# A change to a kernel

A Trainium2 kernel in raw Bass. Each change is traced through the code before it is run; then its result is given, and at the end why.

## The inputs

From the reference program:

~~~python
D_MODEL = 1024
BATCH = 1
SEQ = 1024
DEPTH = 2
N_MEM = 256
EPS = 1e-6
MLA_HEADS = 8
MLA_NOPE = 64
MLA_ROPE = 32
MLA_V = 64
MLA_Q_RANK = 256
MLA_KV_RANK = 128
ROPE_THETA = 10000.0
Q_BLOCK = 128
SSM_HEADS = 4
SSM_HEADDIM = 64
SSM_INNER = SSM_HEADS * SSM_HEADDIM
SSM_GROUPS = 2
SSM_STATE = 64
SSM_CONV = 4
SSM_CHUNK = 128
SSM_XBC = SSM_INNER + 2 * SSM_GROUPS * SSM_STATE
LRU_WIDTH = 256
LRU_BLOCKS = 4
LRU_BLOCK = LRU_WIDTH // LRU_BLOCKS
LRU_CONV = 4
LRU_C = 8.0
MEM_HEADS = 4
MEM_HEAD_DIM = D_MODEL // MEM_HEADS
D_FF = 4 * D_MODEL
MLA_OUT = MLA_HEADS * MLA_V
MIX_WIDTH = MLA_OUT + SSM_INNER + LRU_WIDTH
IN_SPLITS = (
    MLA_Q_RANK,
    MLA_KV_RANK,
    MLA_ROPE,
    SSM_INNER,
    SSM_INNER,
    SSM_GROUPS * SSM_STATE,
    SSM_GROUPS * SSM_STATE,
    SSM_HEADS,
    LRU_WIDTH,
    LRU_WIDTH,
)
D_IN_PROJ = sum(IN_SPLITS)
kernel_name = "hymba_mla_ssd_rglru_trunk"
~~~

The reference program's inputs, by name, type and shape:

~~~text
x: float32 [1, 1024, 1024]
mem: float32 [1, 256, 1024]
positions: int32 [1, 1024]
mix_norm_g: float32 [2, 1024]
w_in: float32 [2, 1024, 1700]
mla_q_norm_g: float32 [2, 256]
mla_kv_norm_g: float32 [2, 128]
mla_w_uq: float32 [2, 256, 768]
mla_w_ukv: float32 [2, 128, 1024]
mla_out_g: float32 [2, 512]
ssm_conv_w: float32 [2, 4, 512]
ssm_conv_b: float32 [2, 512]
ssm_dt_bias: float32 [2, 4]
ssm_a_log: float32 [2, 4]
ssm_d: float32 [2, 4]
ssm_norm_g: float32 [2, 256]
lru_conv_w: float32 [2, 4, 256]
lru_conv_b: float32 [2, 256]
lru_w_a: float32 [2, 4, 64, 64]
lru_b_a: float32 [2, 4, 64]
lru_w_i: float32 [2, 4, 64, 64]
lru_b_i: float32 [2, 4, 64]
lru_lambda: float32 [2, 256]
lru_out_g: float32 [2, 256]
w_out: float32 [2, 1024, 1024]
xattn_norm_g: float32 [2, 1024]
mem_norm_g: float32 [2, 1024]
w_mq: float32 [2, 1024, 1024]
w_mk: float32 [2, 1024, 1024]
w_mv: float32 [2, 1024, 1024]
w_mo: float32 [2, 1024, 1024]
mlp_norm_g: float32 [2, 1024]
w_mlp1: float32 [2, 1024, 4096]
w_mlp2: float32 [2, 4096, 1024]
final_norm_g: float32 [1024]
~~~

## The kernel

This version passes the check below. Parts that the changes do not touch are left out, as marked.

~~~python
from contextlib import ExitStack
import numpy as np
import concourse.bass as bass
from concourse import mybir
F32 = mybir.dt.float32
F32R = mybir.dt.float32r
I32 = mybir.dt.int32
BF16 = mybir.dt.bfloat16
ALU = mybir.AluOpType
ACT = mybir.ActivationFunctionType
AX = mybir.AxisListType
P = 128
DEPTH = 2
T = 1024
HT = 512
NBLK = T // P
# ... lines 17 to 20 left out
HEADS, NOPE, ROPE, DV = 8, 64, 32, 64
DQ = NOPE + ROPE
QR, KVR = 256, 128
SH, SP_, SN, SG = 4, 64, 64, 2
SI = SH * SP_
LW = 256
# ... lines 27 to 30 left out
TILE = 1024
# ... lines 32 to 34 left out
T_CQ, T_CKV, T_MISC, T_XR, T_GT, T_Z, T_XS, T_B, T_C = 0, 2, 3, 4, 6, 8, 10, 12, 13
N_IN = 14
N_TILES = N_IN + 5 * DC + NFB * 8
R_IN = 0
R_OUT = N_IN // 2
# ... lines 40 to 42 left out
U_IN, U_OUT = R_IN, R_OUT
# ... lines 44 to 95 left out
        self.eng, self.sem, self.n = eng, sem, 0
# ... lines 97 to 103 left out
def trunk(nc, xT, memT, posb, ropec, small, final_g, wt, wv, wh, lruw, outT):
    ctx = ExitStack()
    base = 16512
    K = 1024
    def at(name, offset, shape, dt=F32):
        return nc.alloc_sbuf_tensor_at(name, shape, dt, offset=base + offset, align_bytes=4)
    def sem(name):
        return ctx.enter_context(nc.semaphore(name))
    with ctx:
        A, B, RAW = 32 * K, 96 * K, 160 * K
        SPL = RAW + 8 * K
        G1 = SPL + 16 * K
        G2 = G1 + 12 * K
        CST = G2 + 8256
        x = at("x", 0, [P, DC, T])
        hA = at("hA", A, [P, 2, DC, T], F32R)
# ... lines 120 to 122 left out
        kT = [[at(f"kT{c}{h}", A + (16 + 8 * c + 4 * h) * K, [P, T]) for h in range(2)] for c in range(2)]
        y_mla = at("y_mla", A + 32 * K, [P, 4, T])
        v_tok = at("v_tok", A + 48 * K, [P, NBLK, HEADS * DV])
        z_s = at("z_s", B, [P, 2, T])
        xbc = at("xbc", B + 8 * K, [P, 4, T])
        xs_s, b_s, c_s = xbc[:, 0:2, :], xbc[:, 2, :], xbc[:, 3, :]
        xr_s = at("xr_s", B + 24 * K, [P, 2, T])
        gt_s = at("gt_s", B + 32 * K, [P, 2, T])
        cq_s = at("cq_s", B + 40 * K, [P, 2, T])
        ckv_s = at("ckv_s", B + 48 * K, [P, T])
        prob = at("prob", B + 24 * K, [P, 2, T])
        wv_s = at("wv_s", B + 52 * K, [P, HEADS * DV])
# ... lines 135 to 141 stand in the diff
        xv = at("xv", B + 40 * K, [P, 2, D])
        memg = at("memg", B + 48 * K, [P, 2, DC, NMEM], F32R)
        xpT = at("xpT", B + 48 * K, [P, 8, HT])
# ... lines 145 to 152 left out
        ss = at("ss", G1, [P, T])
        rs = at("rs", G1 + 4 * K, [P, T])
        sq = at("sq", G1 + 8 * K, [P, T])
        aU = at("aU", G1, [P, SH, P])
        EL = at("EL", G1 + 2 * K, [P, SH, P])
        EA = at("EA", G1 + 4 * K, [P, SH, P])
        xd = at("xd", G1 + 6 * K, [P, SH, SP_])
        xdd = at("xdd", G1 + 7 * K, [P, SH, SP_])
        sw = at("sw", G1 + 8 * K, [P, SG, 2, P])
# ... lines 162 to 169 stand in the diff
        tri_le = at("tri_le", CST + 512, [P, P])
        tri_gt = at("tri_gt", CST + 1024, [P, P])
        root3 = at("root3", CST + 1536, [P, 3 * NBLK])
        rcol3 = at("rcol3", CST + 1632, [P, 3 * NBLK])
        state = at("state", CST + 2048, [P, 2, SP_])
        sm = at("sm", CST + 2560, [P, NSM])
        o = CST + 2560 + 4 * NSM
        dtt = at("dtt", o, [P, NBLK, SH])
        att = at("att", o + 128, [P, NBLK, SH])
        ones = at("ones", o + 256, [P, 1])
        c8 = at("c8", o + 260, [P, 2, 2])
        root = at("root", o + 276, [P, 8])
        rcol = at("rcol", o + 308, [P, 8])
# ... lines 183 to 186 left out
        aneg = at("aneg", o + 468, [P, SH])
        spt = at("spt", o + 484, [P, 2, 2])
        epsc = at("epsc", o + 500, [P, 1])
# ... lines 190 to 192 left out
        ps = ctx.enter_context(nc.psum_tensor("ps", [P, 8, HT], F32))
        def banks(b, n=2):
            return ps[:, b:b + n, :].rearrange("p b t -> p (b t)")
        rope_d = nc.dram_tensor("rope_tables", [P, T], F32, kind="Internal").ap()
        memn_d = nc.dram_tensor("memory_normed", [P, DC, NMEM], F32, kind="Internal").ap()
        ld_m, ld_p, ld_x, cst, pv, pa, pm, pst, p_sum, p_mm = (
# ... lines 199 to 286 left out
        ld_small, ld_wv, ld_lru, ld_rope, ld_mem = (
# ... lines 288 to 290 left out
        raw_free = [sem(f"raw_free{i}") for i in range(2)]
        w_ready = [sem(f"w_ready{i}") for i in range(2)]
        t_ready = [sem(f"t_ready{i}") for i in range(2)]
        t_free = [sem(f"t_free{i}") for i in range(2)]
        chv, cha = sem("chain_v"), sem("chain_a")
        h_hi, h_lo = sem("h_hi"), sem("h_lo")
        sum_ready, col_ready, root_ready, rcol_ready, bc_ready, bc_done = (
            sem(n) for n in ("sum_ready", "col_ready", "root_ready", "rcol_ready", "bc_ready", "bc_done"))
        sq_ready, sq_used = sem("sq_ready"), sem("sq_used")
        sp_a, sp_v = sem("softplus_a"), sem("softplus_v")
        act_done = sem("act_done")
        conv_done = sem("conv_done")
        gate_ps, gate_done, lru_a, lru_v, lru_xr = (sem(n) for n in ("gate_ps", "gate_done", "lru_a", "lru_v", "lru_xr"))
# ... lines 304 to 310 stand in the diff
        m_aU, m_cz, m_ce, m_sw, m_xd, m_st, m_z = (
            sem(n) for n in ("m_aU", "m_cz", "m_ce", "m_sw", "m_xd", "m_st", "m_z"))
        mix_sum, mix_col, mix_root, mix_rcol, mix_bc, mix_n, mix_hi, mix_lo = (
            sem(n) for n in ("mix_sum", "mix_col", "mix_root", "mix_rcol", "mix_bc", "mix_n", "mix_hi", "mix_lo"))
        mg_v, mg_hi, mg_lo = sem("mg_v"), sem("mg_hi"), sem("mg_lo")
        x_done, xq_done, xk_done, mv_done = (sem(n) for n in ("x_done", "xq_done", "xk_done", "mv_done"))
        xs_ps, xs_max, xs_exp, xp_n, xpt_ps, xpt_sb, xo_ps, xo_hi, xo_lo = (
            sem(n) for n in ("xs_ps", "xs_max", "xs_exp", "xp_n", "xpt_ps", "xpt_sb", "xo_ps", "xo_hi", "xo_lo"))
        hm_t, hm_sq, hm_hi, hm_lo, hm_used = (sem(n) for n in ("hm_t", "hm_sq", "hm_hi", "hm_lo", "hm_used"))
        last_sem = sem("layer_last")
        SCALE = 1.0 / float(np.sqrt(DQ))
        XSCALE = 1.0 / float(np.sqrt(XD))
        N_MIX, N_CQ, N_CKV, N_LRU, N_XA, N_MLP = range(6)
        def g(name, i=0, n=1):
            return sm[:, SM[name] + i:SM[name] + i + n]
# ... lines 326 to 328 left out
        with nc.Fori(0, DEPTH) as layer:
            with nc.Block() as block:
                @block.sync
                def _(sp):
                    sp.dma_start(sm[:, :], small[layer, :, :]).then_inc(ld_small, 16)
                    def load_pair(i, tile):
                        for s in range(2):
                            sp.wait_ge(raw_free[s], i + 1)
                            sp.dma_start(raw[:, s, :], wt[layer, tile + s, :, :]).then_inc(raw_ready[s], 16)
# ... lines 338 to 343 stand in the diff
                        pair_w = wh[layer, 2 * c:2 * c + 2, :, :].rearrange("h p c -> p h c")
                        sp.dma_start(wh_s[c % 2][:, 0:4 * P].rearrange("p (h c) -> p h c", h=2),
                                     pair_w[:, :, 0:2 * P]).then_inc(ld_wh[c % 2], 16)
# ... lines 347 to 357 stand in the diff
                                sp.wait_ge(t_ready[s], R_OUT)
                        elif c == 2:
                            sp.wait_ge(ip_ps, 6)
                        else:
                            sp.wait_ge(side_ps, SIDE_NO["K", 3] + 1)
                        load_heads(c)
                    sp.wait_ge(o_ps, 2 * PAIRS * 2)
                    load_pair(R_OUT, 2 * R_OUT)
                    sp.wait_ge(mix_col, 1)
                    sp.dma_start(mem_s[:, :, :], memn_d).then_inc(ld_mem, 16)
# ... lines 368 to 375 left out
                def _(pool):
# ... lines 377 to 414 left out
                    def gate_z(h):
                        pool.wait_ge(m_st, h + 1)
                        cols = slice(h * P, (h + 1) * P)
                        pool.tensor_tensor(z_s[:, :, cols], z_s[:, :, cols], xs_s[:, :, cols], ALU.mult).then_inc(m_z, 1)
                    def y_square(hf):
                        c, cols = hf // 2, slice((hf % 2) * HT, (hf % 2 + 1) * HT)
                        pool.wait_ge(y_done, hf + 1)
                        if hf < 2:
                            pool.tensor_tensor(acc[:, cols], y_mla[:, c, cols], y_mla[:, c, cols], ALU.mult).then_inc(y_acc, 1)
                            return
                        pool.wait_ge(y_acc, hf)
                        pool.tensor_tensor(ysq[:, :], y_mla[:, c, cols], y_mla[:, c, cols], ALU.mult).then_inc(y_sq, 1)
                        pool.wait_ge(y_sq, hf - 1)
                        pool.tensor_tensor(acc[:, cols], acc[:, cols], ysq[:, :], ALU.add).then_inc(y_acc, 1)
                    for s in range(2):
# ... lines 430 to 439 stand in the diff
                            y_square(2 * c - 1)
                        if c < PAIRS - 1:
                            rope_add(2 * c + 2)
# ... lines 443 to 476 left out
                def _(pe):
                    def tile3(s, buf, rhs, nk=DC, col=0, width=TILE // DC, cols=T, hooks=None, order=None, part_of=None):
                        w_hi = wsp[:, s, 0, :].rearrange("p (k m) -> p k m", m=width)
                        w_lo = wsp[:, s, 1, :].rearrange("p (k m) -> p k m", m=width)
                        n = min(cols, HT)
                        last = None
                        for at_k, k in list(enumerate(order or range(nk)))[part_of or slice(None)]:
                            if hooks:
                                hooks(at_k)
                            for w, part in ((w_hi, 0), (w_hi, 1), (w_lo, 0)):
                                for half in range(cols // n):
                                    last = pe.matmul(ps[:, 2 * buf + half, 0:n], w[:, k, col:col + P],
                                                     rhs(part, k, half * n, n),
                                                     start=(at_k == 0 and w is w_hi and part == 0),
                                                     stop=(at_k == nk - 1 and w is w_lo))
                        return last
                    def pair(r, u, rhs, cols=T, hooks=None, order=None):
                        for s in range(2):
                            pe.wait_ge(w_ready[s], r * 2 + 2)
                            pe.wait_ge(t_free[s], u + 1)
# ... lines 497 to 514 stand in the diff
                            pe.wait_ge(bc_done, N_CKV + 1)
                            pe.wait_ge(ld_lru, 16)
                        for gate in range(2):
                            if ch:
                                pe.wait_ge(gate_done, gate + 1)
                            for half in range(2):
                                last = pe.matmul(ps[:, 4 + 2 * gate + half, :], lw_s[:, gate, ch, :],
                                                 xr_s[:, ch, half * HT:(half + 1) * HT], start=True, stop=True)
                            last.then_inc(gate_ps, 1)
# ... lines 524 to 555 stand in the diff
                            last = pe.matmul(ps[:, bank, :], w[:, k, :], cq_s[:, k, half * HT:(half + 1) * HT],
                                             start=(k == 0), stop=(k == 1))
                        return last
# ... lines 559 to 571 stand in the diff
                            pe.wait_ge(side_a, act_reads(no - 1))
                            pe.wait_ge(side_v, dve_reads(no - 1))
                        aUf = aU[:, :, :].rearrange("p h t -> p (h t)")
                        if kind == "Q":
                            pe.wait_ge(ld_wh[(i // 4) % 2], (i // 8) * 32 + 32)
                            project_q(i // 2, i % 2, 7).then_inc(side_ps, 1)
                        elif kind == "K":
                            project_k(i // 2, i % 2, 7).then_inc(side_ps, 1)
# ... lines 580 to 617 left out
                    def scores(n):
                        c, i, hh = unit(n)
                        q, k = qT[c % 2][hh], kT[c % 2][hh]
                        for j in range(0, i + 1, 4):
                            w = min(4, i + 1 - j) * P
                            dst = ps[:, 2 * (n % 2) + j // 4, 0:w]
# ... lines 624 to 641 left out
                    def outputs(g):
# ... lines 643 to 646 left out
                        for j in range(2 * part + 2):
                            skip = P if j == 2 * part + 1 else 0
                            for hh in range(2):
                                h = 2 * c + hh
                                last = pe.matmul(ps[hh * DV:(hh + 1) * DV, 6, (part % 2) * 2 * P + skip:(part % 2 + 1) * 2 * P],
                                                 v_tok[:, j, h * DV:(h + 1) * DV], probT[hh][:, j, skip:2 * P],
                                                 start=(j == 0), stop=(j == 2 * part + 1))
                        last.then_inc(o_ps, 1)
# ... lines 655 to 663 stand in the diff
                            pe.wait_ge(q_rope, 2 * c + 2)
                    qk_ready(0)
# ... lines 666 to 806 left out
                    with pe.Fori(0, NFB) as b:
# ... lines 808 to 812 left out
                        for j in range(4):
                            s = j % 2
                            pe.wait_ge(w_ready[s], (b * 4 + 2 + j // 2 + R_MLP) * 2 + 2)
                            if j == 0:
# ... lines 817 to 820 left out
                                for m in range(2):
                                    tile3(s, m, of(hm), nk=4, col=m * P, width=2 * P, part_of=slice(3, 4),
                                          hooks=hidden_ready if m == 0 else None).then_inc(t_ready[m], 1)
                                continue
                            for m in range(2):
                                pe.wait_ge(t_free[m], b * 6 + 2 + j + U_MLP + 1)
                                tile3(s, m, of(hm), nk=4, col=m * P, width=2 * P).then_inc(t_ready[m], 1)
                        pe.sem_inc(hm_used, 1)
                @block.scalar
                def _(act):
                    link = Chain(act, cha)
                    def softplus_a(i, v, e, l):
                        act.wait_ge(sp_v, 2 * i + 1)
# ... lines 834 to 861 stand in the diff
                    def lru_act(ch):
                        for gate in range(2):
                            act.wait_ge(gate_ps, 2 * ch + gate + 1)
                            if gate == 0 and ch:
                                act.wait_ge(lru_v, 2 * ch)
                            act.activation(lr[:, gate, :], banks(4 + 2 * gate), ACT.Sigmoid,
                                           bias=g(("b_a", "b_i")[gate], ch)).then_inc(gate_done, 1)
                        act.wait_ge(gate_done, 2 * ch + 2)
# ... lines 870 to 891 stand in the diff
                            ins = act.activation(kT[c % 2][hh][0:NOPE, cols], ps[hh * NOPE:(hh + 1) * NOPE, bank, :], ACT.Copy)
                            if hh or done is ip_a:
                                ins.then_inc(done, 1)
                    def keep_q(head, half, bank, done):
                        cols = slice(half * HT, (half + 1) * HT)
                        act.activation(qT[(head // 2) % 2][head % 2][0:NOPE, cols], ps[0:NOPE, bank, :], ACT.Copy,
                                       scale=SCALE).then_inc(done, 1)
# ... lines 899 to 910 stand in the diff
                        if n >= 2:
                            act.wait_ge(pt_ps, chunks_before(n - 1))
                        act.activation(prob[:, n % 2, 0:w], banks(2 * (n % 2))[:, 0:w], ACT.Exp,
                                       bias=stat(nmx, n), accum_out=stat(esum, n)).then_inc(s_exp, 1)
# ... lines 915 to 934 left out
                    def keep_probs_T(n):
                        i, hh = unit(n)[1:]
# ... lines 937 to 962 left out
                    act.activation(root3[:, 0:2 * NBLK], ps[:, 7, 0:2 * NBLK], ACT.Sqrt, bias=epsc[:, 0:1],
                                   scale=1.0 / (SI // SG))
                    act.activation(root3[:, 2 * NBLK:], ps[:, 7, 2 * NBLK:3 * NBLK], ACT.Sqrt, bias=epsc[:, 0:1],
                                   scale=1.0 / (HEADS * DV)).then_inc(mix_root, 1)
# ... lines 967 to 972 left out
                    def residual_act(i, u, hdst, gain, done):
                        for s in range(2):
                            m = i * 2 + s
                            act.wait_ge(t_free[s], i + u + 2)
                            act.activation(hdst[:, 0, m, :],
                                           x[:, m, :], ACT.Copy,
                                           scale=g(gain, m)).then_inc(h_hi, 1)
# ... lines 980 to 1033 left out
                def _(dve):
                    link = Chain(dve, chv)
                    for s in range(2):
                        dve.sem_inc(t_free[s], 1)
                    dve.sem_inc(hm_used, 1)
                    def softplus_v(i, out, v, e, l):
                        dve.wait_ge(sp_a, i + 1)
                        n = out.shape[-1]
                        u, w = (sq[:, 128:128 + n], sq[:, 192:192 + n])
                        link(dve.tensor_scalar(u, e, 1.0, None, ALU.add))
                        link(dve.tensor_scalar(w, u, -1.0, None, ALU.add))
                        link(dve.tensor_tensor(w, e, w, ALU.subtract))
                        link(dve.reciprocal(u, u))
                        link(dve.tensor_tensor(w, w, u, ALU.mult))
# ... lines 1048 to 1056 stand in the diff
                        dve.scalar_tensor_tensor(hA[:, 1, k, :], x[:, k, :], g("mix_g", k),
                                                 hA[:, 0, k, :].bitcast(F32), ALU.mult, ALU.subtract).then_inc(h_lo, 1)
# ... lines 1059 to 1065 stand in the diff
                    dve.sem_inc(sp_v, 1)
                    softplus_v(0, c8[:, 0, :], spt[:, 0, :], spt[:, 1, :], c8[:, 0, :])
                    link(dve.tensor_scalar(c8[:, 0, :], c8[:, 0, :], 8.0, None, ALU.mult))
                    link(dve.tensor_scalar(c8[:, 1, :], c8[:, 0, :], -1.0, None, ALU.mult))
                    dve.sem_inc(sp_v, 1)
                    dve.tensor_scalar(aneg[:, :], aneg[:, :], -1.0, None, ALU.mult)
# ... lines 1072 to 1081 stand in the diff
                        link(dve.tensor_scalar(out, stage[:, 3:3 + T], w[3], b, ALU.mult, ALU.add))
                        for k in (2, 1, 0):
                            ins = dve.scalar_tensor_tensor(out, stage[:, k:k + T], w[k], out, ALU.mult, ALU.add)
                            if k:
# ... lines 1086 to 1122 stand in the diff
                        link(dve.tensor_tensor(i_, i_, d_, ALU.mult))
                        link(dve.tensor_tensor_scan(d_, a_, i_, 0.0, ALU.mult, ALU.add))
                        dve.wait_ge(act_done, ch + 1)
                        link(dve.tensor_tensor(gt_s[:, ch, :], gt_s[:, ch, :], d_, ALU.mult))
                        dve.sem_inc(lru_v, 1)
                    lru_dve(0)
                    for ch in range(2):
                        take(T_Z + ch, z_s[:, ch, :])
                    lru_dve(1)
                    link(dve.tensor_tensor(sq[:, :], gt_s[:, 0, :], gt_s[:, 0, :], ALU.mult))
# ... lines 1133 to 1176 stand in the diff
                        dve.tensor_reduce(stat(nmx, n), banks(2 * (n % 2))[:, 0:w], AX.X, ALU.max, negate=True).then_inc(s_max, 1)
                    def recip_sums(hf):
                        dve.wait_ge(s_exp, 8 * hf + 8)
                        dve.reciprocal(rinv[:, :, :], esum[:, :, 4 * (hf % 2):4 * (hf % 2) + 4]).then_inc(r_inv, 1)
                    def keep_y(hf):
                        cols = slice((hf % 2) * HT, (hf % 2 + 1) * HT)
                        dve.wait_ge(o_ps, 2 * hf + 2)
                        dve.wait_ge(side_a, act_reads(SIDE_NO["RB", hf]))
                        dve.tensor_tensor(y_mla[:, hf // 2, cols], ps[:, 6, :], rbs[:, :], ALU.mult).then_inc(y_done, 1)
                    def side_dve(kind, h):
# ... lines 1187 to 1207 left out
                        else:
# ... lines 1209 to 1215 left out
                            for gr in range(SG):
                                cols = slice(h * P, (h + 1) * P)
                                ins = dve.scalar_tensor_tensor(xs_s[:, gr, cols], xs_s[:, gr, cols], g("d_skip", gr),
                                                               ps[:, 7, gr * P:(gr + 1) * P], ALU.mult, ALU.add)
                            ins.then_inc(m_st, 1)
                            dve.wait_ge(m_st, h + 1)
# ... lines 1222 to 1228 stand in the diff
                            link.restart()
                        if n + 1 < UNITS:
                            row_max(n + 1)
                        if n and n % NBLK == 0:
# ... lines 1233 to 1476 left out
~~~

## The check

Each version is built for the chip and then run in the instruction-level simulator with its race detector on. The run must end, and the outputs must be finite and agree with the reference within bounds. A version can fail by a data race, a semaphore race, a deadlock, NaN or inf, wrong values, a read of memory that it has not written, or a refusal by the build. The simulator fills memory that was never written with NaN and refuses most reads of bytes that still belong to an earlier tile.

## Change 1, to the kernel above

~~~diff
--- before.py
+++ after.py
@@ -135,7 +135,6 @@
         ysq = at("ysq", B + 52 * K, [P, HT])
         wh0 = at("wh0", B + 54 * K, [P, 2 * WH])
         q_tmp = at("q_tmp", B + 54 * K + 2560, [P, T])
-        rbs = at("rbs", B + 58 * K + 2560, [P, HT])
         lr = at("lr", B + 8 * K, [P, 4, T])
         xq = at("xq", B, [P, DC, T])
         xk = at("xk", B + 32 * K, [P, DC, NMEM])
@@ -162,8 +161,9 @@
         ce = at("ce", G1 + 10 * K, [P, SG, 2, P])
         stage = at("stage", G2, [P, T + 8])
         lw_s = at("lw_s", G2 + 4160, [P, 2, 2, P])
-        cs = at("cs", G2, [P, T])
-        acc = at("acc", G2 + 4 * K, [P, T])
+        cs = [at("cs0", G2 + 6208, [P, HT]), at("cs1", B + 60 * K + 512, [P, HT])]
+        acc = at("acc", G2, [P, T])
+        rbs = at("rbs", G2 + 4160, [P, HT])
         mem_s = at("mem_s", G2, [P, DC, NMEM])
         xprob = at("xprob", G2, [P, 2, XH, NMEM])
         ident = at("ident", CST, [P, P])
@@ -304,7 +304,7 @@
         dt_ps, prep = sem("dt_ps"), sem("prep")
         v_ps, v_done = sem("v_ps"), sem("v_done")
         ip_ps, ip_a, ip_v = sem("first_qk_ps"), sem("first_qk_act"), sem("first_qk_dve")
-        q_rope, k_rope = sem("q_rope"), sem("k_rope")
+        q_rope, k_rope, k_rot = sem("q_rope"), sem("k_rope"), sem("k_rot")
         side_ps, side_a, side_v = sem("side_ps"), sem("side_act"), sem("side_dve")
         s_ps, s_max, s_exp, pt_ps, pt_sb, o_ps = (sem(n) for n in ("s_ps", "s_max", "s_exp", "pt_ps", "pt_sb", "o_ps"))
         r_inv, y_done, y_sq, y_acc = sem("r_inv"), sem("y_done"), sem("y_sq"), sem("y_acc")
@@ -338,6 +338,11 @@
                     load_pair(0, 0)
                     sp.dma_start(lw_s[:, :, :, :], lruw[layer, :, :, :, :]).then_inc(ld_lru, 16)
                     sp.dma_start(wv_s[:, :], wv[layer, :, :]).then_inc(ld_wv, 16)
+                    sp.wait_ge(pst, 32)
+                    for half in range(2):
+                        tokens = slice(half * HT, (half + 1) * HT)
+                        sp.dma_start(cs[half][NOPE:DQ, :], rope_d[0:ROPE, tokens]).then_inc(ld_rope, 16)
+                        sp.dma_start(cs[half][DQ:P, :], rope_d[DQ:P, tokens]).then_inc(ld_rope, 16)
                     with sp.Fori(1, R_OUT) as i:
                         load_pair(i, 2 * i)
                     def load_heads(c):
@@ -347,11 +352,6 @@
                         sp.dma_start(wh_s[c % 2][:, 4 * P:2 * WH].rearrange("p (h c) -> p h c", h=2),
                                      pair_w[:, :, 2 * P:WH]).then_inc(ld_wh[c % 2], 16)
                     load_heads(0)
-                    sp.wait_ge(conv_done, 6)
-                    sp.wait_ge(gate_done, 4)
-                    sp.wait_ge(pst, 32)
-                    sp.dma_start(cs[NOPE:DQ, :], rope_d[0:ROPE, :]).then_inc(ld_rope, 16)
-                    sp.dma_start(cs[DQ:P, :], rope_d[DQ:P, :]).then_inc(ld_rope, 16)
                     for c in range(1, PAIRS):
                         if c == 1:
                             for s in range(2):
@@ -430,10 +430,11 @@
                         pool.wait_ge(t_ready[s], R_OUT)
                     pool.memset(cz[:, :, :], 0.0).then_inc(m_cz, 1)
                     pool.wait_ge(m_cz, 1)
-                    pool.wait_ge(prep, 2)
-                    pool.wait_ge(act_done, 8)
                     rope_add(0)
                     rope_add(1)
+                    pool.wait_ge(prep, 1)
+                    pool.wait_ge(k_rope, 4)
+                    pool.wait_ge(act_done, 8)
                     ssd_inputs(0)
                     for c in range(PAIRS):
                         if c:
@@ -497,18 +498,22 @@
                             tile3(s, s, rhs, cols=cols, hooks=hooks if s == 0 else None, order=order).then_inc(t_ready[s], 1)
                     def of(h):
                         return lambda part, k, c, n: h[:, part, k, c:c + n]
-                    def stats(i, src):
+                    def sum_cols(i, src, bank=7):
                         pe.wait_ge(sum_ready, i + 1)
-                        if i:
-                            pe.wait_ge(bc_done, i)
                         for b in range(NBLK):
-                            last = pe.matmul(ps[:, 7, b:b + 1], src[:, b * P:(b + 1) * P], ones[:, 0:1], start=True, stop=True)
+                            last = pe.matmul(ps[:, bank, b:b + 1], src[:, b * P:(b + 1) * P], ones[:, 0:1],
+                                             start=True, stop=True)
                         last.then_inc(col_ready, 1)
+                    def spread(i, bank=4, cols=rcol):
                         pe.wait_ge(rcol_ready, i + 1)
                         for b in range(NBLK):
-                            last = pe.matmul(ps[:, 4 + b // 4, (b % 4) * P:(b % 4 + 1) * P],
-                                             rcol[:, b:b + 1].to_broadcast([P, P]), ident[:, :], start=True, stop=True)
+                            last = pe.matmul(ps[:, bank + b // 4, (b % 4) * P:(b % 4 + 1) * P],
+                                             cols[:, b:b + 1].to_broadcast([P, P]), ident[:, :], start=True, stop=True)
                         last.then_inc(bc_ready, 1)
+                    def stats(i, src):
+                        pe.wait_ge(bc_done, i)
+                        sum_cols(i, src)
+                        spread(i)
                     def lru_gates(ch):
                         pe.wait_ge(lru_xr, ch + 1)
                         if ch == 0:
@@ -524,32 +529,47 @@
                     def chunk_ready(k):
                         pe.wait_ge(h_hi, k + 1)
                         pe.wait_ge(h_lo, k + 1)
+                    def halves(n, buf, between, free=None):
+                        s, u = n % 2, n // 2
+                        pe.wait_ge(w_ready[s], u * 2 + 2)
+                        if buf < 2:
+                            pe.wait_ge(t_free[s], u + 1)
+                        tile3(s, buf, of(hA), part_of=slice(0, 4))
+                        between()
+                        tile3(s, buf, of(hA), part_of=slice(4, 8)).then_inc(t_ready[s], 1)
+                    def whole(n):
+                        s, u = n % 2, n // 2
+                        pe.wait_ge(w_ready[s], u * 2 + 2)
+                        pe.wait_ge(t_free[s], u + 1)
+                        tile3(s, s, of(hA)).then_inc(t_ready[s], 1)
                     pair(0, U_IN, of(hA), hooks=chunk_ready)
-                    stats(N_MIX, ss)
-                    with pe.Fori(1, 3) as i:
-                        pair(i, i, of(hA))
-                    stats(N_CQ, sq)
-                    stats(N_CKV, lr[:, 1, :])
-                    pair(3, 3, of(hA))
+                    sum_cols(N_MIX, ss)
+                    halves(T_CKV, 2, lambda: spread(N_MIX, bank=6))
+                    whole(T_MISC)
+                    whole(T_XR)
+                    whole(T_XR + 1)
+                    whole(T_GT)
+                    pe.wait_ge(bc_done, N_MIX + 1)
+                    sum_cols(N_CQ, sq)
+                    sum_cols(N_CKV, lr[:, 1, :], bank=6)
+                    def spread_ranks():
+                        spread(N_CQ)
+                        spread(N_CKV, bank=6, cols=rcol3)
+                    pe.wait_ge(t_free[0], T_CKV // 2 + 2)
+                    halves(T_GT + 1, 1, spread_ranks)
                     lru_gates(0)
-                    pair(4, 4, of(hA))
+                    whole(T_Z)
+                    whole(T_Z + 1)
                     lru_gates(1)
-                    pair(5, 5, of(hA))
+                    whole(T_XS)
+                    whole(T_XS + 1)
                     pe.wait_ge(gate_done, 4)
                     for b in range(NBLK):
                         last = pe.transpose(ps[:, 6, b * 32:(b + 1) * 32], ss[0:32, b * P:(b + 1) * P], ident[0:32, 0:32])
                     last.then_inc(dt_ps, 1)
-                    stats(N_LRU, sq)
-                    pair(6, 6, of(hA))
-                    pe.wait_ge(prep, 1)
-                    pe.wait_ge(ld_wv, 16)
-                    pe.wait_ge(t_free[0], U_OUT + 1)
-                    pe.wait_ge(t_free[1], U_OUT + 1)
-                    for b in range(NBLK):
-                        if b == 6:
-                            pe.wait_ge(sp_v, 3)
-                        pe.matmul(ps[:, b, :], ckv_s[:, b * P:(b + 1) * P], wv_s[:, :],
-                                  start=True, stop=True).then_inc(v_ps, 1)
+                    sum_cols(N_LRU, sq)
+                    halves(T_B, 0, lambda: spread(N_LRU))
+                    whole(T_C)
                     def project_q(head, half, bank):
                         w = wh_s[(head // 2) % 2][:, (head % 2) * 2 * P:(head % 2 + 1) * 2 * P].rearrange("p (k c) -> p k c", k=2)
                         for k in range(2):
@@ -559,13 +579,26 @@
                     def project_k(c, half, bank):
                         return pe.matmul(ps[:, bank, :], wh_s[c % 2][:, 4 * P:2 * WH], ckv_s[:, half * HT:(half + 1) * HT],
                                          start=True, stop=True)
+                    pe.wait_ge(bc_done, N_LRU + 1)
                     pe.wait_ge(ld_wh[0], 32)
                     for n in range(6):
-                        pe.wait_ge(v_done, n + 1)
                         if n < 2:
-                            project_k(0, n, n).then_inc(ip_ps, 1)
-                        else:
-                            project_q((n - 2) // 2, n % 2, n).then_inc(ip_ps, 1)
+                            project_k(0, n, 4 + n).then_inc(ip_ps, 1)
+                            continue
+                        if n == 2:
+                            pe.wait_ge(sp_v, 3)
+                        elif n == 4:
+                            pe.wait_ge(t_free[0], U_OUT + 1)
+                        project_q((n - 2) // 2, n % 2, (4 + n) % 8).then_inc(ip_ps, 1)
+                    pe.wait_ge(ld_wv, 16)
+                    pe.wait_ge(t_free[1], U_OUT + 1)
+                    for b in range(NBLK):
+                        if b >= 2:
+                            pe.wait_ge(ip_a, (2, 4, 5, 6, 7, 8)[b - 2])
+                        if b >= 4:
+                            pe.wait_ge(ip_v, b - 3)
+                        pe.matmul(ps[:, (b + 2) % 8, :], ckv_s[:, b * P:(b + 1) * P], wv_s[:, :],
+                                  start=True, stop=True).then_inc(v_ps, 1)
                     def side(kind, i):
                         no = SIDE_NO[kind, i]
                         if no:
@@ -655,9 +688,10 @@
                     def qk_ready(n):
                         c = unit(n)[0]
                         if n == 0:
-                            pe.wait_ge(ip_a, 8)
-                            pe.wait_ge(ip_v, 4)
+                            pe.wait_ge(v_done, NBLK)
                             pe.wait_ge(k_rope, 4)
+                            pe.wait_ge(q_rope, 1)
+                        elif n == 1:
                             pe.wait_ge(q_rope, 2)
                         elif n % (2 * NBLK) == 0:
                             pe.wait_ge(side_a, act_reads(SIDE_NO["K", 2 * c + 1]))
@@ -834,28 +868,27 @@
                         link(act.activation(e, v, ACT.Abs))
                         link(act.activation(e, e, ACT.Exp, scale=-1.0))
                         act.activation(l, e, ACT.Ln, bias=ones[:, 0:1]).then_inc(sp_a, 1)
-                    def root_of(i, width):
+                    def root_of(i, width, out=root[:, :], bank=7):
                         act.wait_ge(col_ready, i + 1)
-                        act.activation(root[:, :], ps[:, 7, 0:8], ACT.Sqrt, bias=epsc[:, 0:1], scale=1.0 / width)\
+                        act.activation(out, ps[:, bank, 0:NBLK], ACT.Sqrt, bias=epsc[:, 0:1], scale=1.0 / width)\
                             .then_inc(root_ready, 1)
-                    def keep_rstd(i):
+                    def keep_rstd(i, bank=4):
                         act.wait_ge(bc_ready, i + 1)
-                        act.activation(rs[:, :], banks(4), ACT.Copy).then_inc(bc_done, 1)
+                        act.activation(rs[:, :], banks(bank), ACT.Copy).then_inc(bc_done, 1)
                     act.wait_ge(ld_small, 16)
                     act.wait_ge(ld_x, 16)
                     for k in range(DC):
                         act.activation(hA[:, 0, k, :], x[:, k, :], ACT.Copy, scale=g("mix_g", k)).then_inc(h_hi, 1)
                     for k in range(DC):
-                        if k >= 1:
-                            act.wait_ge(sq_used, k)
-                        act.activation(sq[:, :], x[:, k, :], ACT.Square).then_inc(sq_ready, 1)
+                        if k >= 2:
+                            act.wait_ge(sq_used, k - 1)
+                        act.activation((sq, rs)[k % 2][:, :], x[:, k, :], ACT.Square).then_inc(sq_ready, 1)
                     link(act.activation(aneg[:, :], g("a_log", 0, SH), ACT.Exp))
                     softplus_a(0, spt[:, 0, :], spt[:, 1, :], c8[:, 0, :])
                     root_of(N_MIX, D)
-                    keep_rstd(N_MIX)
+                    keep_rstd(N_MIX, bank=6)
                     root_of(N_CQ, QR)
-                    root_of(N_CKV, KVR)
-                    act.wait_ge(pst, 32)
+                    root_of(N_CKV, KVR, out=root3[:, 0:NBLK], bank=6)
                     for ch in range(2):
                         act.wait_ge(t_free[ch], 3 + 2)
                         act.activation(gt_s[:, ch, :], gt_s[:, ch, :], ACT.Gelu_apprx_tanh).then_inc(act_done, 1)
@@ -870,22 +903,21 @@
                         link(act.activation(lr[:, 2, :], lr[:, 0, :], ACT.Exp, scale=c8[:, 1, ch:ch + 1]))
                         act.activation(lr[:, 0, :], lr[:, 0, :], ACT.Tanh, scale=c8[:, 0, ch:ch + 1]).then_inc(lru_a, 1)
                         act.wait_ge(lru_v, 2 * ch + 1)
-                        act.activation(lr[:, 3, :], lr[:, 3, :], ACT.Sqrt, scale=2.0).then_inc(lru_a, 1)
+                        act.activation(lr[:, 3, :], lr[:, 3, :], ACT.Sqrt).then_inc(lru_a, 1)
                     lru_act(0)
                     for ch in range(2):
                         act.wait_ge(t_free[ch], 4 + 2)
                         act.activation(z_s[:, ch, :], z_s[:, ch, :], ACT.Silu).then_inc(act_done, 1)
                     lru_act(1)
-                    for j, dst in enumerate((xs_s[:, 0, :], xs_s[:, 1, :], b_s[:, :], c_s[:, :])):
-                        if j == 0:
-                            root_of(N_LRU, LW)
-                        elif j == 1:
-                            softplus_a(1, sq[:, 0:32], sq[:, 32:64], sq[:, 64:96])
+                    def smooth(j):
+                        dst = (xs_s[:, 0, :], xs_s[:, 1, :], b_s[:, :], c_s[:, :])[j]
                         act.wait_ge(conv_done, 3 + j)
                         act.activation(dst, dst, ACT.Silu).then_inc(act_done, 1)
-                    for b in range(NBLK):
-                        act.wait_ge(v_ps, b + 1)
-                        act.activation(v_tok[:, b, :], ps[:, b, :], ACT.Copy).then_inc(v_done, 1)
+                    root_of(N_LRU, LW)
+                    smooth(0)
+                    softplus_a(1, sq[:, 0:32], sq[:, 32:64], sq[:, 64:96])
+                    smooth(1)
+                    smooth(2)
                     def keep_k(c, half, bank, done):
                         cols = slice(half * HT, (half + 1) * HT)
                         for hh in range(2):
@@ -899,12 +931,17 @@
                     for n in range(6):
                         act.wait_ge(ip_ps, n + 1)
                         if n < 2:
-                            keep_k(0, n, n, ip_a)
+                            keep_k(0, n, 4 + n, ip_a)
                         else:
-                            keep_q((n - 2) // 2, n % 2, n, ip_a)
-                    act.wait_ge(prep, 2)
-                    for c, hh in ((0, 1), (1, 0), (1, 1)):
-                        act.activation(kT[c][hh][NOPE:DQ, :], kT[0][0][NOPE:DQ, :], ACT.Copy).then_inc(k_rope, 1)
+                            keep_q((n - 2) // 2, n % 2, (4 + n) % 8, ip_a)
+                        if n == 1:
+                            act.wait_ge(k_rot, 1)
+                            for hh in range(2):
+                                act.activation(kT[0][hh][NOPE:DQ, :], ss[NOPE:DQ, :], ACT.Copy).then_inc(k_rope, 1)
+                    smooth(3)
+                    for b in range(NBLK):
+                        act.wait_ge(v_ps, b + 1)
+                        act.activation(v_tok[:, b, :], ps[:, (b + 2) % 8, :], ACT.Copy).then_inc(v_done, 1)
                     def probs(n):
                         w = (unit(n)[1] + 1) * P
                         act.wait_ge(s_max, n + 1)
@@ -1048,9 +1085,9 @@
                         link(dve.tensor_tensor(w, w, l, ALU.add))
                         link(dve.scalar_tensor_tensor(out, v, 0.0, w, ALU.max, ALU.add))
                         return out
-                    def rcol_of(i):
+                    def rcol_of(i, out=rcol[:, :], of=root[:, :]):
                         dve.wait_ge(root_ready, i + 1)
-                        dve.reciprocal(rcol[:, :], root[:, :]).then_inc(rcol_ready, 1)
+                        dve.reciprocal(out, of).then_inc(rcol_ready, 1)
                     dve.wait_ge(ld_small, 16)
                     for k in range(DC):
                         dve.wait_ge(h_hi, k + 1)
@@ -1059,7 +1096,7 @@
                     link(dve.memset(ss[:, :], 0.0))
                     for k in range(DC):
                         dve.wait_ge(sq_ready, k + 1)
-                        dve.tensor_tensor(ss[:, :], ss[:, :], sq[:, :], ALU.add).then_inc(sq_used, 1)
+                        dve.tensor_tensor(ss[:, :], ss[:, :], (sq, rs)[k % 2][:, :], ALU.add).then_inc(sq_used, 1)
                         dve.wait_ge(sq_used, k + 1)
                     dve.sem_inc(sum_ready, 1)
                     link(dve.tensor_scalar(spt[:, 0, :], g("lam", 0, 2), -1.0, None, ALU.mult))
@@ -1072,10 +1109,11 @@
                     link(dve.memset(stage[:, 0:3], 0.0))
                     rcol_of(N_MIX)
                     dve.wait_ge(bc_done, N_MIX + 1)
-                    def take(t, out):
+                    def take(t, out, buf=None):
                         s, u = t % 2, t // 2
                         dve.wait_ge(t_ready[s], u + 1)
-                        dve.tensor_tensor(out, banks(2 * s), rs[:, :], ALU.mult).then_inc(t_free[s], 1)
+                        dve.tensor_tensor(out, banks(2 * (s if buf is None else buf)), rs[:, :], ALU.mult)\
+                            .then_inc(t_free[s], 1)
                         dve.wait_ge(t_free[s], u + 2)
                     def conv(t, out, w, b):
                         take(t, stage[:, 3:3 + T])
@@ -1086,37 +1124,44 @@
                                 link(ins)
                         link(ins)
                         dve.sem_inc(conv_done, 1)
-                    dve.wait_ge(pst, 32)
+                    take(T_CQ + 1, cq_s[:, 1, :])
                     take(T_CQ, cq_s[:, 0, :])
-                    take(T_CQ + 1, cq_s[:, 1, :])
                     link(dve.tensor_tensor(sq[:, :], cq_s[:, 0, :], cq_s[:, 0, :], ALU.mult))
                     link(dve.tensor_tensor(lr[:, 0, :], cq_s[:, 1, :], cq_s[:, 1, :], ALU.mult))
                     link(dve.tensor_tensor(sq[:, :], sq[:, :], lr[:, 0, :], ALU.add))
                     dve.sem_inc(sum_ready, 1)
-                    take(T_CKV, ckv_s[:, :])
+                    take(T_CKV, ckv_s[:, :], buf=2)
                     link(dve.tensor_tensor(lr[:, 1, :], ckv_s[:, :], ckv_s[:, :], ALU.mult))
                     dve.sem_inc(sum_ready, 1)
                     take(T_MISC, ss[:, :])
+                    dve.wait_ge(ld_rope, 64)
+                    for half in range(2):
+                        tokens = slice(half * HT, (half + 1) * HT)
+                        dve.tensor_tensor(ss[NOPE:DQ, tokens], ss[NOPE:DQ, tokens], cs[half][NOPE:DQ, :], ALU.mult)
+                        link(dve.tensor_tensor(q_tmp[NOPE:DQ, tokens], ss[DQ:P, tokens], cs[half][DQ:P, :], ALU.mult))
+                    for half in range(2):
+                        dve.tensor_scalar(cs[half][NOPE:P, :], cs[half][NOPE:P, :], SCALE, None, ALU.mult)
+                    link(dve.tensor_tensor(ss[NOPE:DQ, :], ss[NOPE:DQ, :], q_tmp[NOPE:DQ, :], ALU.add))
+                    dve.sem_inc(k_rot, 1)
                     for ch in range(2):
                         conv(T_XR + ch, xr_s[:, ch, :], [g("lru_cw", 4 * ch + k) for k in range(4)], g("lru_cb", ch))
                         dve.sem_inc(lru_xr, 1)
+                    take(T_GT, gt_s[:, 0, :])
                     rcol_of(N_CQ)
+                    rcol_of(N_CKV, out=rcol3[:, 0:NBLK], of=root3[:, 0:NBLK])
                     dve.wait_ge(bc_ready, N_CQ + 1)
                     for k in range(2):
                         last = dve.scalar_tensor_tensor(cq_s[:, k, :], cq_s[:, k, :], g("q_g", k), banks(4), ALU.mult, ALU.mult)
                     last.then_inc(bc_done, 1)
-                    rcol_of(N_CKV)
                     dve.wait_ge(bc_ready, N_CKV + 1)
-                    dve.scalar_tensor_tensor(ckv_s[:, :], ckv_s[:, :], g("kv_g"), banks(4), ALU.mult, ALU.mult)\
+                    dve.scalar_tensor_tensor(ckv_s[:, :], ckv_s[:, :], g("kv_g"), banks(6), ALU.mult, ALU.mult)\
                         .then_inc(bc_done, 1)
-                    for ch in range(2):
-                        take(T_GT + ch, gt_s[:, ch, :])
+                    take(T_GT + 1, gt_s[:, 1, :])
                     def lru_dve(ch):
                         r_, i_, a_, d_ = (lr[:, j, :] for j in range(4))
                         dve.wait_ge(lru_a, 2 * ch + 1)
-                        link(dve.tensor_scalar(d_, r_, 1.0, None, ALU.add))
-                        link(dve.reciprocal(d_, d_))
-                        link(dve.tensor_tensor(d_, d_, r_, ALU.mult))
+                        link(dve.tensor_tensor(d_, a_, a_, ALU.mult))
+                        link(dve.scalar_tensor_tensor(d_, d_, 1.0, r_, ALU.add, ALU.mult))
                         dve.sem_inc(lru_v, 1)
                         link(dve.tensor_tensor(i_, i_, xr_s[:, ch, :], ALU.mult))
                         dve.wait_ge(lru_a, 2 * ch + 2)
@@ -1133,44 +1178,36 @@
                     link(dve.tensor_tensor(lr[:, 3, :], gt_s[:, 1, :], gt_s[:, 1, :], ALU.mult))
                     link(dve.tensor_tensor(sq[:, :], sq[:, :], lr[:, 3, :], ALU.add))
                     dve.sem_inc(sum_ready, 1)
-                    for j, (t, dst) in enumerate(((T_XS, xs_s[:, 0, :]), (T_XS + 1, xs_s[:, 1, :]),
-                                                  (T_B, b_s[:, :]), (T_C, c_s[:, :]))):
-                        if j == 0:
-                            rcol_of(N_LRU)
-                            dve.wait_ge(bc_ready, N_LRU + 1)
-                            for ch in range(2):
-                                last = dve.scalar_tensor_tensor(gt_s[:, ch, :], gt_s[:, ch, :], g("lru_g", ch), banks(4), ALU.mult, ALU.mult)
-                            last.then_inc(bc_done, 1)
-                            dve.sem_inc(prep, 1)
-                        conv(t, dst, [g("ssm_cw", 4 * j + k) for k in range(4)], g("ssm_cb", j))
-                        if j == 0:
-                            dve.wait_ge(dt_ps, 1)
-                            v, e, l = (sq[:, 32 * j:32 * j + 32] for j in range(3))
-                            v3 = v.rearrange("p (b h) -> p b h", h=SH)
-                            link(dve.tensor_tensor(v3, ps[:, 6, 0:256].rearrange("p (b c) -> p b c", c=32)[:, :, 0:SH],
-                                                   g("dt_b", 0, SH).unsqueeze(1).to_broadcast([P, NBLK, SH]), ALU.add))
-                            dve.sem_inc(sp_v, 1)
-                        elif j == 1:
-                            softplus_v(1, dtt[:, :, :].rearrange("p b h -> p (b h)"), v, e, l)
-                            link(dve.tensor_tensor(att[:, :, :], dtt[:, :, :],
-                                                   aneg[:, :].unsqueeze(1).to_broadcast([P, NBLK, SH]), ALU.mult))
-                            link(dve.memset(state[:, :, :], 0.0))
-                    dve.wait_ge(ld_rope, 32)
-                    for s in range(2):
-                        dve.wait_ge(t_ready[s], R_OUT)
-                    dve.tensor_tensor(kT[0][0][NOPE:DQ, :], ss[NOPE:DQ, :], cs[NOPE:DQ, :], ALU.mult)
-                    link(dve.tensor_tensor(q_tmp[NOPE:DQ, :], ss[DQ:P, :], cs[DQ:P, :], ALU.mult))
-                    dve.tensor_scalar(cs[NOPE:P, :], cs[NOPE:P, :], SCALE, None, ALU.mult).then_inc(k_rope, 1)
-                    link(dve.tensor_tensor(kT[0][0][NOPE:DQ, :], kT[0][0][NOPE:DQ, :], q_tmp[NOPE:DQ, :], ALU.add))
+                    def ssm_conv(j):
+                        dst = (xs_s[:, 0, :], xs_s[:, 1, :], b_s[:, :], c_s[:, :])[j]
+                        conv(T_XS + j, dst, [g("ssm_cw", 4 * j + k) for k in range(4)], g("ssm_cb", j))
+                    ssm_conv(0)
+                    dve.wait_ge(dt_ps, 1)
+                    v, e, l = (sq[:, 32 * j:32 * j + 32] for j in range(3))
+                    v3 = v.rearrange("p (b h) -> p b h", h=SH)
+                    rcol_of(N_LRU)
+                    link(dve.tensor_tensor(v3, ps[:, 6, 0:256].rearrange("p (b c) -> p b c", c=32)[:, :, 0:SH],
+                                           g("dt_b", 0, SH).unsqueeze(1).to_broadcast([P, NBLK, SH]), ALU.add))
+                    dve.sem_inc(sp_v, 1)
+                    ssm_conv(1)
+                    softplus_v(1, dtt[:, :, :].rearrange("p b h -> p (b h)"), v, e, l)
+                    link(dve.tensor_tensor(att[:, :, :], dtt[:, :, :],
+                                           aneg[:, :].unsqueeze(1).to_broadcast([P, NBLK, SH]), ALU.mult))
+                    link(dve.memset(state[:, :, :], 0.0))
+                    dve.wait_ge(bc_ready, N_LRU + 1)
+                    for ch in range(2):
+                        last = dve.scalar_tensor_tensor(gt_s[:, ch, :], gt_s[:, ch, :], g("lru_g", ch), banks(4), ALU.mult, ALU.mult)
+                    last.then_inc(bc_done, 1)
                     dve.sem_inc(prep, 1)
-                    dve.wait_ge(k_rope, 1)
+                    ssm_conv(2)
+                    ssm_conv(3)
                     def rotate_q(head, half, bank, done):
                         cols = slice(half * HT, (half + 1) * HT)
                         if head and half == 0:
                             dve.wait_ge(q_rope, head)
                         dve.tensor_tensor(qT[(head // 2) % 2][head % 2][NOPE:DQ, cols], ps[NOPE:DQ, bank, :],
-                                          cs[NOPE:DQ, cols], ALU.mult)
-                        dve.tensor_tensor(q_tmp[NOPE:DQ, cols], ps[DQ:P, bank, :], cs[DQ:P, cols], ALU.mult).then_inc(done, 1)
+                                          cs[half][NOPE:DQ, :], ALU.mult)
+                        dve.tensor_tensor(q_tmp[NOPE:DQ, cols], ps[DQ:P, bank, :], cs[half][DQ:P, :], ALU.mult).then_inc(done, 1)
                     def row_max(n):
                         dve.wait_ge(s_ps, n + 1)
                         w = (unit(n)[1] + 1) * P
@@ -1222,7 +1259,9 @@
                             dve.sem_inc(side_v, 1)
                     for n in range(2, 6):
                         dve.wait_ge(ip_ps, n + 1)
-                        rotate_q((n - 2) // 2, n % 2, n, ip_v)
+                        rotate_q((n - 2) // 2, n % 2, (4 + n) % 8, ip_v)
+                    for hh in range(2):
+                        dve.tensor_copy(kT[1][hh][NOPE:DQ, :], ss[NOPE:DQ, :]).then_inc(k_rope, 1)
                     row_max(0)
                     for n in range(UNITS):
                         if n % (2 * NBLK) == 0:
~~~

### Trace

1. The hunks, in order.
- `rbs` leaves B; `cs` becomes two [P, HT] halves (G2+6208, B+60K+512); `acc` goes to G2, `rbs` to G2+4160; new semaphore `k_rot`.
- SP: four rope DMAs move early, `ld_rope` reaches 64; waits `conv_done` 6 and `gate_done` 4 go.
- Pool: `rope_add(0/1)` now precede `prep` 1, `k_rope` 4, `act_done` 8.
- PE: `stats` splits into `sum_cols`/`spread`; `halves`/`whole` replace `pair`; T_CKV uses banks 4-5; K/Q use banks 4,5,6,7,0,1; V uses (b+2)%8; `qk_ready(0)` waits change.
- ACT: squares alternate `sq`/`rs`; bank arguments; `root3`; Sqrt loses `scale=2.0`; `kT[0]` rope rows are copied from `ss`.
- DVE: takes reordered, K rotation in place in `ss`, new LRU formula, `dt` add after `rcol_of(N_LRU)`, `kT[1]` copies.

2. Layout. `lw_s` is 2048 bytes at G2+4160, ending at 6208. `cs0` runs 6208 to 8256, which is CST. `q_tmp` starts at B+54K+2560 = 57856 and ends at 61952 = 60K+512, where `cs1` starts; `cs1` ends at 64000, under RAW at 65536. `wv_s` ends at B+54K. The new tensors abut without overlap.

3. Do the early rope DMAs land on live bytes? `mem_s` (8 KiB at G2) and `memg` cover these bytes later in a layer, and the DMAs open the next layer's block. `pst` 32 guards `rope_d`. DVE reads after `dve.wait_ge(ld_rope, 64)`, the full 4×16, so no partial count passes. The handling of semaphores across layers is left out.

4. Squares. For k=2 ACT waits `sq_used` ≥1, the add that read `sq` at k=0. For k=7 it waits ≥6, the add of k=5 that read `rs`. `keep_rstd` rewrites `rs` after `bc_ready` 1, which follows `sum_ready` 1 and therefore `sq_used` 8.

5. PE opening. `sum_cols(N_MIX)` writes bank 7. `halves(2, 2, ...)` writes banks 4-5 for k 0..3. `spread` then writes banks 6-7 after `rcol_ready` 1, which implies `root_of` has read bank 7. The open group in banks 4-5 keeps its bits, since the starts in between hit other banks. `start` at `at_k == 0` and `stop` at 7 survive the slicing because `enumerate` comes first.

6. `t_ready`/`t_free`. `halves(2)` skips `t_free[0]`, so `t_ready[0]` can reach 2 before take(T_CQ); the wait ≥1 is still met by tile 0 first, as matmuls finish in order (the Trainium skill, "TensorE: Matmul & The Clock Gate"). `whole(T_MISC)` needs `t_free[1]` 2 from take(1), which needs `bc_done` 1 and, from the opening `pair`, `t_ready[1]` 1. `whole(T_XR)` needs `t_free[0]` 3, which comes from take(T_CKV) after take(T_CQ) freed banks 0-1. `whole(T_GT)` needs 4 from the conv of tile 4. No cycle forms.

7. Rank statistics. After `bc_done` 1 (ACT done with banks 6-7), N_CQ goes to bank 7 and N_CKV to bank 6. `spread(N_CQ)` writes banks 4-5, which take(T_CKV) freed at `t_free[0]` 3. `spread(N_CKV)` writes banks 6-7 after `rcol_ready` 3, which implies both roots are done. `rcol` is rewritten after `root_ready` 2, downstream of `spread(N_MIX)`. DVE's order take(T_GT), both `rcol_of`, `bc_ready` 2 and 3, take(7) matches PE's. `lru_gates(0)` waits `bc_done` 3.

8. In-place rotation of `ss` rows 64..96. The link after each half's second op covers the same-engine reads of `ss` and `q_tmp`. The SCALE of `cs` follows the linked reads, so K is unscaled as before, and the final link covers the scaling. The `ss[DQ:P]`/`cs[DQ:P]` inputs both start at partition 96. The `dt` transpose reads only rows 0..32.

9. LRU formula. With a = exp(−c·r) and t = tanh(c·r): (1+a²)·t = (1+e^(−2x))·(1−e^(−2x))/(1+e^(−2x)) = 1−a². The old 2t/(1+t) is also 1−e^(−2x). ACT links the write of `a_` before the Tanh that raises `lru_a`. The values agree.

10. The `dt` add writes `sq[:, 0:32]`, which `sum_cols(N_LRU, sq)` reads. `rcol_of(N_LRU)` waits `root_ready` 4, which follows `col_ready` 4. That wait closes it. Deadlock check: `whole(10)`, `whole(11)`, transposes, `sum_cols`, then `halves(T_B)` waits `t_free[0]` 7 from `ssm_conv(0)` and `rcol_ready` 4. ACT's `root_of(N_LRU)` is reached before `smooth(0)`. The transposes write bank 6 after `gate_done` 4.

11. First K/Q. Banks 4-5 are free after `bc_done` 4. Bank 6 waits `sp_v` 3 (two earlier increments plus the `dt` add). Bank 7's last read is `root_of(N_LRU)`, behind `rcol_ready` 4. Bank 0 waits `t_free[0]` 8, the take of tile 12. `kT` lies inside `hA`: ACT writes it after `ip_ps` 1, and that matmul is queued after `whole(T_C)`, so in-order completion closes it. The rope copies into `kT[0]` come after n==1 and `k_rot` 1.

12. V matmuls. `keep_k` adds 2 per call, so `ip_a` counts 2, 4, then 5..8. b=0,1 use banks 2,3 after `t_free[1]` 8. b=2 uses bank 4 at `ip_a` 2; b=3 bank 5 at 4; b=4 bank 6 at 5 with `ip_v` 1; b=7 bank 1 at 8 with `ip_v` 4. All match. `v_tok` at A+48K is also in `hA` and is written after `v_ps`.

13. ACT `keep_q` and DVE `rotate_q` read the same bank on rows 0..64 and 64..128, in different quadrants; the Trainium skill, "PSUM — Partial Sum Buffer", allows that. For head 1, `rotate_q` waits `q_rope` 1 from Pool, and Pool no longer blocks before `rope_add`. `k_rope` 4 needs DVE's copies, which follow. The body of `rope_add` is left out.

14. Aliases of `ss`. `aU` and `EL` cover G1..G1+4K. Pool's `ssd_inputs(0)` now waits `k_rope` 4, that is both ACT and both DVE copies out of `ss`. `act_done` 8 comes from `smooth(3)`; `softplus_v(1)` precedes `prep` 1. PE's side work follows `qk_ready(0)`, which has `k_rope` 4.

15. `acc` overlays `stage`, first written after `y_done` 1, long after the last conv. `rbs` overlays `lw_s`, last read by `lru_gates(1)`; its writer is left out, but side work follows `v_done` 8. `acc` ends at G2+4096, below `rbs`.

16. `qk_ready(0)`: `v_done` 8 implies `ip_a` 8 and `ip_v` 4 through step 12, so banks 0-1 and 7 are clear. `prob` overlays `xr_s`, which is finished by then. Unit 1 waits `q_rope` 2; the body of `unit` is left out.

17. The removed `pst` 32 waits on ACT and DVE. take(T_CQ+1) now writes `cq_s`, and `lr`, `ckv_s` and `ss` are written, before `ld_rope` 64 implies `pst` 32. The prologue that raises `pst` is left out, so no conflict can be shown.

18. Weighing. Every printed bank, alias and count closes, and no wait cycle appears. The riskiest printed access is the reuse of banks 6-7 by `spread(N_CKV, bank=6)`, closed by `pe.wait_ge(rcol_ready, i + 1)`. The residual risk is a data race in step 17. The forecast is a pass.

Verdict before the run: it passes the check (chance of passing: 66 in 100).

### Result

The version passed the check. It also gave the right result on a Trainium2 chip.

## Why change 1 passed

A near version failed with a data race:

~~~text
PsumBankConflict: PSUM bank conflict (core 0): Activation READ(ps) and the earlier PE WRITE(ps) both use PSUM bank 7, partitions 0-31, and nothing orders them: the earlier instruction is PE instruction #372 and engine Activation is only synchronized with PE instructions through #364.
Prior Instruction I-1548 :  PE Matmult out=[dt.float32@ps_set+3599:[[4096, 128], [1, 1]]] in=[dt.float32@ones_115_set:[[1, 128], [1, 1]], dt.float32@lr_74_set+1920:[[4096, 128], [1, 128]]] start_tensor_calc=True stop_tensor_calc=True tile_size=(128, 128) tile_position=(0, 0)  update:S[col_ready]++1
[cut]
~~~

From that version to this one (the hunks that bear on the fault; one other is left out):

~~~diff
--- before.py
+++ after.py
@@ -499,8 +499,8 @@
                     def of(h):
                         return lambda part, k, c, n: h[:, part, k, c:c + n]
-                    def sum_cols(i, src, cell=0):
+                    def sum_cols(i, src, bank=7):
                         pe.wait_ge(sum_ready, i + 1)
                         for b in range(NBLK):
-                            last = pe.matmul(ps[:, 7, cell + b:cell + b + 1], src[:, b * P:(b + 1) * P], ones[:, 0:1],
+                            last = pe.matmul(ps[:, bank, b:b + 1], src[:, b * P:(b + 1) * P], ones[:, 0:1],
                                              start=True, stop=True)
                         last.then_inc(col_ready, 1)
@@ -552,5 +552,5 @@
                     pe.wait_ge(bc_done, N_MIX + 1)
                     sum_cols(N_CQ, sq)
-                    sum_cols(N_CKV, lr[:, 1, :], cell=NBLK)
+                    sum_cols(N_CKV, lr[:, 1, :], bank=6)
                     def spread_ranks():
                         spread(N_CQ)
@@ -869,7 +869,7 @@
                         link(act.activation(e, e, ACT.Exp, scale=-1.0))
                         act.activation(l, e, ACT.Ln, bias=ones[:, 0:1]).then_inc(sp_a, 1)
-                    def root_of(i, width, out=root[:, :], cell=0):
+                    def root_of(i, width, out=root[:, :], bank=7):
                         act.wait_ge(col_ready, i + 1)
-                        act.activation(out, ps[:, 7, cell:cell + NBLK], ACT.Sqrt, bias=epsc[:, 0:1], scale=1.0 / width)\
+                        act.activation(out, ps[:, bank, 0:NBLK], ACT.Sqrt, bias=epsc[:, 0:1], scale=1.0 / width)\
                             .then_inc(root_ready, 1)
                     def keep_rstd(i, bank=4):
@@ -889,5 +889,5 @@
                     keep_rstd(N_MIX, bank=6)
                     root_of(N_CQ, QR)
-                    root_of(N_CKV, KVR, out=root3[:, 0:NBLK], cell=NBLK)
+                    root_of(N_CKV, KVR, out=root3[:, 0:NBLK], bank=6)
                     for ch in range(2):
                         act.wait_ge(t_free[ch], 3 + 2)
~~~

The tightest spot is the back-to-back pair `sum_cols(N_CQ, sq)` and `sum_cols(N_CKV, lr[:, 1, :], bank=6)`. ACT's `root_of(N_CQ, QR)` waits only for `col_ready` 2, raised by the last matmul of the first call, and then reads `ps[:, 7, 0:8]`. Nothing orders that read against the second call's eight matmuls. The argument `bank=6`, matched in `root_of(N_CKV, KVR, out=root3[:, 0:NBLK], bank=6)`, keeps them apart; `pe.wait_ge(bc_done, N_MIX + 1)` frees banks 6-7 from `keep_rstd` beforehand.

The near version passed `cell=NBLK`, so the second call wrote columns 8 to 15 of bank 7. The message fits: I-1548 reads `lr`, writes element 3599 = 7×512 + 15 and updates `col_ready`, so it is the last N_CKV matmul. ACT is synchronized through #364, eight instructions before #372, which is likely the last N_CQ matmul; the reader is `root_of(N_CQ, QR)`, since the N_CKV `root_of` waits for `col_ready` 3, which #372 itself raises.

The rule comes from the Trainium skill, "PSUM — Partial Sum Buffer", and the message agrees: two engines on one bank and quadrant collide even at disjoint columns, so the guard is by bank, not address. No chip run of the near version is shown. Before the change, each `stats` call after the first waited for the previous statistic's `bc_done` before writing, which ordered the shared bank 7.

The trace in hindsight. Step 7 holds the deciding facts: N_CQ in bank 7, N_CKV in bank 6, both after `bc_done` 1. It stated the split without testing the ACT read of bank 7 against the N_CKV matmuls, and step 18 named `spread(N_CKV, bank=6)` as riskiest instead. Step 13 is wrong that Pool no longer blocks before `rope_add`: the diff still prints the waits on `t_ready[s]` and `m_cz` ahead of it, and only the `prep` and `act_done` waits moved. Steps 3, 13, 15, 16 and 17 rested on left-out lines: semaphores across layers, `rope_add`, the writer of `rbs`, `unit`, and the prologue raising `pst`. The run with the race detector settles these doubts for the checker, step 17's removed `pst` 32 waits among them; the chip run gave the right result.

To carry over. When a change issues two PE result groups back to back and another engine reads the first after only its own semaphore, check that the second group writes a different PSUM bank or quadrant; disjoint columns of one bank do not suffice.
